# A change to a kernel

A Trainium2 kernel in raw Bass. Each change is traced through the code before it is run; then its result is given, and at the end why.

## The inputs

From the reference program:

~~~python
D_MODEL = 1024
BATCH = 1
SEQ = 256
DEPTH = 2
GLA_HEADS = 4
GLA_VW = D_MODEL // 2
GLA_DV = GLA_VW // GLA_HEADS
GLA_KW = GLA_VW // 2
GLA_DK = GLA_KW // GLA_HEADS
GLA_LORA = 16
GLA_TAU = 16.0
GLA_CHUNK = 64
RWKV_W = D_MODEL - GLA_VW
RWKV_HEAD = 64
RWKV_HEADS = RWKV_W // RWKV_HEAD
RWKV_W_LORA = 32
RWKV_A_LORA = 32
RWKV_G_LORA = 96
RWKV_LNX_EPS = 64e-5
ATT_HEADS = 8
ATT_HEAD = D_MODEL // ATT_HEADS
IDX_HEADS = 8
IDX_DIM = 64
TOPK_MAX = 256
Q_BLOCK = 128
ROPE_THETA = 10000.0
NEG = -1e30
PEER_HEADS = 8
PEER_DKEY = 128
PEER_NKEYS = 128
PEER_N_EXPERTS = PEER_NKEYS * PEER_NKEYS
PEER_TOPK = 16
PEER_TOKEN_BLOCK = 128
DN_ALPHA = (2 * DEPTH) ** 0.25
DN_BETA = (8 * DEPTH) ** -0.25
LN_EPS = 1e-5
N_EVEN = (DEPTH + 1) // 2
N_ODD = DEPTH // 2
GLA_SPLITS = (GLA_KW, GLA_KW, GLA_VW, GLA_VW, GLA_LORA)
RWKV_SPLITS = (RWKV_W, RWKV_W, RWKV_W, RWKV_W_LORA, RWKV_A_LORA, RWKV_G_LORA)
GLA_IN = sum(GLA_SPLITS)
RWKV_IN = sum(RWKV_SPLITS)
F32 = jnp.float32
def setup_inputs(seed=0):
    out = dict(first_inputs(seed))
    for name, value in second_inputs(seed + 1).items():
        if name != "x":
            out[name + "_2"] = value
    return out
def setup_inputs(seed=0):
    import zlib
    import numpy as np
    out = dict(_drawn_inputs(seed))
    spreads = {}
    factors = {'gla_a_b': 3.246,
     'rwkv_w2': 8.0,
     'rwkv_lnx_b': 2.705,
     'norm_mix_g_2': 3.392,
     'conv_b_2': 11.827,
     'conv_ln_g_2': 18.013,
     'conv_ln_b_2': 16.28,
     'hgrn_onorm_g_2': 8.0,
     'norm_xa_g_2': 8.0,
     'norm_mem_g_2': 7.655,
     'router_group_b_2': 64.0,
     'router_expert_b_2': 43.904,
     'final_norm_g_2': 7.858,
     'norm_ffn_g_2': 8.0,
     'router_group_w_2': 3.857,
     'router_expert_w_2': 3.713,
     'moe_w_gate_2': 3.492,
     'moe_w_up_2': 3.306,
     'moe_w_down_2': 3.3}
    for name, (base, spread) in spreads.items():
        noise = np.random.default_rng([zlib.crc32(name.encode()), seed]).standard_normal(out[name].shape)
        drawn = base * np.exp(spread * noise) if base else spread * noise
        out[name] = jnp.asarray(drawn.astype(out[name].dtype))
    for name, factor in factors.items():
        out[name] = (out[name] * factor).astype(out[name].dtype)
    return out
~~~

## The kernel

This version passes the check below. Parts that the changes do not touch are left out, as marked.

~~~python
from contextlib import ExitStack
import numpy as np
import concourse.bass as bass
from concourse import mybir
ALU = mybir.AluOpType
ACT = mybir.ActivationFunctionType
AXX = mybir.AxisListType.X
F32 = mybir.dt.float32
U32 = mybir.dt.uint32
I32 = mybir.dt.int32
F32R = mybir.dt.float32r
P = 128
T = 256
TT = T // P
# ... lines 15 to 30 left out
SLOT = 4096
NSLOT = 4
JC = 2
# ... lines 34 to 70 left out
FIX = ["gqk", "gsm", "gv", "gg", "rr", "rk", "rv", "eo0", "eo1", "pq00", "pq01",
# ... lines 72 to 75 left out
SEQ = {}
# ... lines 77 to 111 left out
def two_blocks(nc, x, mem, consts, cols, rows, small, subk, wfix, peer, moe, gtab, ctab, kvtab, out):
    ring_at = -(-nc.sbuf_base // 32) * 32
    ring = nc.alloc_sbuf_tensor("ring", [P, NSLOT, SLOT], F32)
# ... lines 115 to 128 left out
    arena = nc.alloc_sbuf_tensor("arena", [P, 23800], F32)
    rounded = nc.alloc_sbuf_tensor_at("rounded", [P, 23800], F32R, offset=arena_at)
    ps = nc.alloc_psum_tensor("ps", [P, 8, 512], F32)
    htab = nc.dram_tensor("hidden_table", (P, NKEYS * T), F32).ap()
    ytab = nc.dram_tensor("expert_rows", ((NEXP + 3) * P, D), F32).ap()
    def A(off, *shape):
        n = 1
        for d in shape:
            n *= d
        v = arena[:, off:off + n]
        if len(shape) == 2:
            return v.rearrange("p (a b) -> p a b", a=shape[0])
        if len(shape) == 3:
            return v.rearrange("p (a b c) -> p a b c", a=shape[0], b=shape[1])
        return v
# ... lines 144 to 156 left out
    def bank(b, *shape):
        v = ps[:, b, :]
        n = 1
        for d in shape:
            n *= d
        v = v[:, 0:n] if shape else v
        if len(shape) == 2:
            return v.rearrange("p (a b) -> p a b", a=shape[0])
        if len(shape) == 3:
            return v.rearrange("p (a b c) -> p a b c", a=shape[0], b=shape[1])
        return v
    def over(ap, axis, n):
        v = ap.unsqueeze(axis)
        s = list(v.shape)
        s[axis] = n
        return v.to_broadcast(s)
    def along(ap, n):
        return over(ap, len(ap.shape), n)
    ident = K("ident")
    sems = {}
    def S(name):
        if name not in sems:
            sems[name] = nc.alloc_semaphore(name)
        return sems[name]
# ... lines 181 to 193 left out
    at_seq = {n: name for name, n in SEQ.items() if name in FIX}
# ... lines 195 to 214 left out
        for tt in range(TT):
# ... lines 216 to 220 left out
    def take_transposed(dve, dst, use, gain=None):
        for tt in range(TT):
            for q in range(2):
                g = 2 * tt + q
                dve.wait_ge(S("rows_turned"), ROWS_T[use] + g + 1)
                if gain is None:
                    dve.tensor_copy(dst[:, 4 * q:4 * q + 4, tt * P:(tt + 1) * P], bank(g, 4, P)).then_inc(S("rows_taken"), 1)
# ... lines 228 to 236 left out
    def pe_tokens(pe, w, c0, n, lhs, tt, b, kd=KD):
# ... lines 238 to 243 left out
    def layer_norm_rows(dve, key, n_parts, src, width, eps, tmp):
# ... lines 245 to 251 left out
        for i in range(n_parts):
            link(dve.tensor_scalar(src(i), src(i), tmp[:, i, 12:13], tmp[:, i, 15:16], ALU.subtract, ALU.mult))
# ... lines 254 to 256 left out
    def dve_rms(dve, key, src, width, rs, tmp, dst):
        link(dve.tensor_tensor(tmp, src, src, ALU.mult))
# ... lines 259 to 262 left out
        return dve.tensor_tensor(dst, src, along(rs, width), ALU.mult)
# ... lines 264 to 267 left out
    rt, at, bt, kt, bh, kh = (A(o, 4, T) for o in (8192, 9216, 10240, 12048, 13072, 14096))
# ... lines 269 to 276 left out
    ko_tok = A(20496, TT, T)
    AT = A(21008, 2, 4, P)
    Sg = A(22032, 3, 4, P)
    dec = A(23568, 2, 4)
    ms = A(23576, 8)
# ... lines 282 to 290 stand in the diff
    Uu, Yy = A(16144, TT, 512), A(17168, TT, 512)
    Spad = A(18192, 4, 8, 64)
    T1 = A(20240, 4, 64)
    ysq = A(20496, TT, 512)
    bonus = A(23600, 16)
# ... lines 296 to 321 left out
    def even_tensor(pe):
# ... lines 323 to 326 left out
        mm, ev = S("ein_mm"), S("ein_ev")
# ... lines 328 to 364 left out
        for tt in range(TT):
# ... lines 366 to 387 left out
        for tt in range(TT):
# ... lines 389 to 402 left out
        mm, ev = S("rw_mm"), S("rw_ev")
        pe.wait_ge(S("ein_ev"), 14)
        pe.wait_ge(S("even_scalar"), EVEN_ACT["rw_small"])
        for n, (w, src, kp) in enumerate((("w2", 0, 32), ("a2", 1, 32))):
            for i in range(4):
                last = pe.matmul(ps[:, 2 * n + i // 2, (i % 2) * T:(i % 2 + 1) * T], sw(w, kp)[:, i * P:(i + 1) * P],
                                 rsm[0:kp, src, 0:T], start=True, stop=True)
            last.then_inc(mm, 1)
        pe.wait_ge(S("even_vector"), EVEN_DVE["gla_state"])
        for tt in range(TT):
# ... lines 413 to 416 left out
        for tt in range(TT):
# ... lines 418 to 422 left out
        for i in range(4):
            for tt in range(TT):
                o = (i % 2) * T + tt * P
                last = pe.matmul(ps[:, i // 2, o:o + P], kinv[:, 8 * tt + 2 * i:8 * tt + 2 * i + 2, :].rearrange("p h e -> p (h e)"),
                                 ident,
                                 start=True, stop=True)
        last.then_inc(mm, 1)
        pe.wait_ge(S("even_vector"), EVEN_DVE["rw_rk"])
        for tt in range(TT):
            for i in range(4):
                o = 8 * tt + 2 * i
# ... lines 434 to 521 stand in the diff
                pe.wait_ge(ev, 2 * c)
                for h in range(8):
                    last = pe.matmul(ps[q, 0, 64 * h:64 * h + 64], AhT[:, h // 2, 64 * c:64 * c + 64],
                                     Spad[:, c, h, :], start=True, stop=True)
                last.then_inc(mm, 1)
            if c < NC64 - 1:
                pe.wait_ge(ev, 2 * c + 1)
                for i in range(4):
                    last = pe.matmul(ps[:, 1, i * P:(i + 1) * P], bhtok[q, tt, i * P:(i + 1) * P],
# ... lines 531 to 533 left out
        for tt in range(TT):
            for h in range(8):
                i, p = h // 2, h % 2
                pe.matmul(ps[:, 4 + tt, 64 * h:64 * h + 64], BR[:, i, (2 * p + tt) * P:(2 * p + tt + 1) * P],
                          Uu[:, tt, 64 * h:64 * h + 64], start=True, stop=False, skip_group_check=True)
                for c in range(2 * tt, 2 * tt + 2):
                    if c > 0:
                        q = 64 * (c % 2)
                        last = pe.matmul(ps[q:q + 64, 4 + tt, 64 * h:64 * h + 64], rt[:, i, 64 * c:64 * c + 64],
# ... lines 543 to 553 left out
    def even_scalar(act):
        mm, ev = S("ein_mm"), S("ein_ev")
        act.wait_ge(mm, 1)
        act.copy(gqT, bank(0, 2, T)).then_inc(ev, 1)
        act.wait_ge(mm, 2)
        act.copy(gkT, bank(1, 2, T)).then_inc(ev, 1)
# ... lines 560 to 562 left out
        act.copy(rsm[0:32, 0, 1:T + 1], ps[0:32, 2, T:2 * T]).then_inc(ev, 1)
        act.wait_ge(mm, 4)
        act.copy(rsm[0:32, 1, 1:T + 1], ps[0:32, 3, 0:T])
        act.copy(rsm[0:96, 2, 1:T + 1], ps[0:96, 3, T:2 * T]).then_inc(ev, 1)
# ... lines 567 to 572 left out
        for g in range(4, 6):
            act.wait_ge(mm, g + 1)
            act.copy(gv[:, g - 4, :], bank(g % 4)).then_inc(ev, 1)
# ... lines 576 to 583 left out
        for g in range(8, 14):
            act.wait_ge(mm, g + 1)
            n, h = (g - 8) // 2, g % 2
            act.copy(raw[n][:, 2 * h:2 * h + 2, 1:T + 1], bank(g % 4, 2, T)).then_inc(ev, 1)
# ... lines 588 to 590 left out
        act.wait_ge(S("rw_mm"), 1)
# ... lines 592 to 595 left out
        act.wait_ge(S("rw_mm"), 2)
# ... lines 597 to 599 left out
        act.wait_ge(S("rw_mm"), 3)
        for tt in range(TT):
            last = act.copy(g_sb[:, tt, :], bank(4 + 2 * tt))
        last.then_inc(S("even_scalar"), 1)
        act.wait_ge(S("rw_mm"), 4)
        act.activation(ps[:, 0, 0:16], ps[:, 0, 0:16], ACT.Sqrt).then_inc(S("even_scalar"), 1)
        act.wait_ge(S("even_vector"), EVEN_DVE["rw_L"])
        act.activation(rt, L_, ACT.Exp)
        act.activation(at, at, ACT.Exp)
        act.activation(bt, L_, ACT.Exp, scale=-1.0)
        act.activation(bh, bh, ACT.Exp)
# ... lines 611 to 644 stand in the diff
        std_on_scalar(act, "ln0", lnst[:, :, 14:15])
    def even_vector(dve):
        take_transposed(dve, xT, "xt0")
        dve.wait_ge(S("gz_mm"), 1)
        dve.wait_ge(S("small_in"), 48)
        for i in range(2):
# ... lines 651 to 655 left out
        for i in range(2):
            for c in range(NC64):
                q = slice(c * C64, (c + 1) * C64)
# ... lines 659 to 668 left out
        mm, ev = S("gla_mm"), S("gla_ev")
# ... lines 670 to 672 left out
        for h2 in range(2):
            dve.wait_ge(mm, 2 + h2)
            dve.copy_predicated(AT[:, h2], over(K("incl64").bitcast(U32), 1, 4), bank(6 + h2, 4, P)).then_inc(ev, 1)
        def mix(n):
            name, dst = (("mu_r", r_), ("mu_k", k_), ("mu_v", v_))[n]
# ... lines 678 to 706 left out
        for tt in range(TT):
# ... lines 708 to 738 left out
        dve.wait_ge(S("rw_mm"), 5)
# ... lines 740 to 745 left out
        dve.tensor_tensor(rt, rt, r_, ALU.mult)
        dve.scalar_tensor_tensor(at, kk_, -1.0, at, ALU.mult, ALU.mult)
        link(dve.tensor_tensor(kt, k_, bt, ALU.mult))
        dve.tensor_tensor(bt, a_, bt, ALU.mult)
        link(dve.tensor_tensor(kh, k_, bh, ALU.mult))
        link(dve.tensor_tensor(bh, a_, bh, ALU.mult))
        dve.wait_ge(S("rw_mm"), 6)
# ... lines 753 to 758 left out
        link(dve.reciprocal(ms, ms))
        o8 = o_gla.rearrange("p a (h e) -> p (a h) e", e=P)
        link(dve.tensor_tensor(o8, o8, along(ms, P), ALU.mult))
        link(dve.tensor_tensor(o8, o8, over(rowS[:, 0:P], 1, 8), ALU.mult))
        dve.wait_ge(S("ein_ev"), 8)
        link(dve.tensor_tensor(cat[:, :, 0:512], o_gla, gg, ALU.mult))
# ... lines 765 to 820 stand in the diff
            q, tt = slice(64 * (c % 2), 64 * (c % 2) + 64), c // 2
            if c == 0:
                dve.tensor_copy(Uu[q, 0, :], TNV[q, 0, :]).then_inc(ev, 1)
            else:
                n_mm += 1
                dve.wait_ge(mm, n_mm)
                dve.tensor_tensor(Uu[q, tt, :], ps[q, 0, :], TNV[q, tt, :], ALU.add).then_inc(ev, 1)
            if c < NC64 - 1:
                kv = KV[:, :, 64 * c:64 * c + 64]
                if c > 0:
                    for p in range(2):
                        s = slice(64 * p, 64 * p + 64)
# ... lines 833 to 838 left out
                for p in range(2):
                    s = slice(64 * p, 64 * p + 64)
# ... lines 841 to 844 left out
        for tt in range(TT):
            dve.wait_ge(mm, n_mm + 1 + tt)
            last = dve.tensor_tensor(Yy[:, tt, :], bank(4 + tt), Yv[:, tt, :], ALU.add)
# ... lines 848 to 904 left out
        for tt in range(TT):
# ... lines 906 to 924 left out
        for tt in range(TT):
# ... lines 926 to 931 left out
    def take_memory_group(act, g):
        b = 5 if g == 7 else 4 + g % 4
        act.wait_ge(S("memory_mm"), 4 + g + 1)
        if g < 4:
            dst = kv_out[:, 512 * g:512 * g + 512]
        else:
            dst = kv_out.rearrange("p (a d) -> p a d", a=TT)[:, g % 2, 512 * (g // 2 - 2):512 * (g // 2 - 1)]
        if g == 4:
            act.wait_ge(S("kv_stored"), 16)
        act.copy(dst, bank(b)).then_inc(S("memory_ev"), 1)
# ... lines 942 to 946 left out
        for tt in range(TT):
# ... lines 948 to 953 left out
        for tt in range(TT):
# ... lines 955 to 961 left out
    SHARE = TG // 8
    BLOCK = JG // JC
    NB = 4
    EXP_AT, SLOTS_AT, GATES_FROM, GATES_TO = 23, 30, 32, 60
    MEMORY_AT = 20
    def groups_at(c):
        first, many = GATES_FROM, GATES_TO - GATES_FROM
# ... lines 969 to 975 left out
        pe.matmul(dst, lh, rh, start=start, stop=False, **kw)
        pe.matmul(dst, lh, rl_, start=False, stop=False, **kw)
        return pe.matmul(dst, ll, rh, start=False, stop=stop, **kw)
# ... lines 979 to 1003 left out
        for tt in range(TT):
# ... lines 1005 to 1066 left out
    def peer_scalar(act, l):
        hb, gb = PEER_SLOTS * l, GROUPS * l
        def round_x():
            act.wait_ge(S("rows_taken"), ROWS_T[f"xtp{l}"] + 4)
            act.copy(xT_hi, xT[:, :, :]).then_inc(S("x_hi"), 1)
        round_x()
        for g in range(4):
            act.wait_ge(S("pq_mm"), 4 * l + g + 1)
            act.copy(qTp[:, 2 * g:2 * g + 2, :], bank(4 + g, 2, T)).then_inc(S("pq_ev"), 1)
        for b in range(8):
            tt, c, h4 = b // 4, b // 2 % 2, b % 2
            act.wait_ge(S("psc_mm"), 8 * l + b + 1)
            act.copy(s_sb[:, tt, 8 * c + 4 * h4:8 * c + 4 * h4 + 4, :], bank(b, 4, P)).then_inc(S("psc_ev"), 1)
        def split_u(c, j):
# ... lines 1081 to 1085 left out
            act.copy(u_hi[m % NB], u_raw(c, j)).then_inc(S("w1_hi"), 1)
        def gelu(c):
# ... lines 1088 to 1091 left out
            at = c % BLOCK * JC
            act.activation(h_out[q % 2][:, at:at + JC, :], bank(c % 2, JC, T), ACT.Gelu).then_inc(S("h_gelu"), 1)
# ... lines 1094 to 1097 left out
        def take_gates(g):
# ... lines 1099 to 1102 left out
            u, at = g % 2, g % SHARE * 8
# ... lines 1104 to 1108 left out
        def split_v(c, j):
# ... lines 1110 to 1116 left out
            act.copy(v_hi[m % NB], v_raw(c, j)).then_inc(S("w2_hi"), 1)
        def round_coef(c):
# ... lines 1119 to 1123 left out
            at = c % BLOCK * JC
            act.copy(coef_hi[c % 2], h_in[c // BLOCK % 2][:, at:at + JC, :]).then_inc(S("coef_hi"), 1)
# ... lines 1126 to 1152 left out
    def peer_vector(dve, l):
# ... lines 1154 to 1192 left out
        for tt in range(TT):
# ... lines 1194 to 1199 left out
        for tt in range(TT):
# ... lines 1201 to 1234 left out
        def one_hots(g):
# ... lines 1236 to 1238 left out
            dve.tensor_tensor(ohJ[u], over(K("iota"), 1, 8), along(JT[:, t8], P), ALU.is_equal).then_inc(S("g_j"), 1)
# ... lines 1240 to 1249 left out
        def product(c):
# ... lines 1251 to 1253 left out
            at = c % BLOCK * JC
# ... lines 1255 to 1261 left out
        def residue_coef(c):
            at = c % BLOCK * JC
# ... lines 1264 to 1276 left out
        for tt in range(TT):
# ... lines 1278 to 1286 left out
    def load_peer(sp, l):
        hb, gb = PEER_SLOTS * l, GROUPS * l
        def load_u(c):
            if c >= 4:
                sp.wait_ge(S("w1_lo"), JC * (hb + c - 3))
            elif c % 2 == 0:
                last = before_peer[l]
                name, count = used[at_seq[last - (last - (3, 0)[c // 2]) % NSLOT]]
                sp.wait_ge(S(name), count)
            sp.dma_start(half_slot(c % 4), peer[hb + c, :, 0:2048]).then_inc(half_full[c % 4], 16)
        def load_v(c):
            if c >= 8:
                sp.wait_ge(S("w2_lo"), JC * (hb + c - 7))
            elif c < 4:
                sp.wait_ge(S("w1_lo"), JC * (hb + PEER_SLOTS - 4 + c + 1))
            elif c < 6:
                for q in range(2):
                    sp.wait_ge(h_stored[q], 16 * (8 * l + 8))
            else:
                sp.wait_ge(S("h_mm"), JC * (hb + PEER_SLOTS))
            sp.dma_start(half_slot(c % 8), peer[hb + c, :, 2048:4096]).then_inc(half_full[c % 8], 16)
        def load_block(b):
            q = b % 2
            if b >= 2:
                sp.wait_ge(S("coef"), hb + BLOCK * (b - 1))
            else:
                for n in range(2):
                    sp.wait_ge(g_stored[n], 16 * (4 * l + 4))
            sp.wait_ge(h_stored[q], 16 * (8 * l + b // 2 + 1))
# ... lines 1316 to 1334 left out
        for tt in range(TT):
# ... lines 1336 to 1361 left out
        for tt in range(TT):
# ... lines 1363 to 1365 left out
        for n, src in enumerate((k_rot, ki_rot)):
# ... lines 1367 to 1372 left out
        for tt in range(TT):
# ... lines 1374 to 1427 left out
        for n, (dst, b, w) in enumerate(((qi_raw, 4, 512), (kv_raw, 6, 328), (q_raw[:, :, 0:512], 0, 512),
                                         (q_raw[:, :, 512:1024], 2, 512))):
# ... lines 1430 to 1433 left out
        for tt in range(TT):
# ... lines 1435 to 1451 left out
        def rotate(dst, src, n, half, cs, sn, dup=1):
# ... lines 1453 to 1463 left out
        for tt in range(TT):
# ... lines 1465 to 1476 left out
        for tt in range(TT):
# ... lines 1478 to 1501 left out
        for tt in range(TT):
# ... lines 1503 to 1571 left out
        mm, ev = S("in2_mm"), S("in2_ev")
# ... lines 1573 to 1611 left out
        for tt in range(TT):
# ... lines 1613 to 1617 left out
        for tt in range(TT):
            for h in range(4):
                last = pe.transpose(ps[:, 4 + tt, h * P:(h + 1) * P], kd[:, h, tt * P:(tt + 1) * P], ident)
        mm, ev = S("h2_mm"), S("h2_ev")
# ... lines 1622 to 1631 left out
        for tt in range(TT):
# ... lines 1633 to 1642 left out
        for tt in range(TT):
# ... lines 1644 to 1647 left out
        for tt in range(TT):
# ... lines 1649 to 1653 left out
        for tt in range(TT):
# ... lines 1655 to 1665 left out
    def mix2_scalar(act):
# ... lines 1667 to 1674 left out
        for name in IN2:
            dst, fn = dsts[name]
# ... lines 1677 to 1717 left out
    def mix2_vector(dve):
# ... lines 1719 to 1776 left out
        for tt in range(TT):
# ... lines 1778 to 1782 left out
        dve.tensor_tensor(cu, cu, over(rowS[:, 512:1024], 1, TT), ALU.add).then_inc(S("cv"), 1)
# ... lines 1784 to 1786 left out
        for tt in range(TT):
# ... lines 1788 to 1792 left out
        mm, ev = S("h2_mm"), S("h2_ev")
# ... lines 1794 to 1812 left out
        for tt in range(TT):
# ... lines 1814 to 1822 left out
        for tt in range(TT):
# ... lines 1824 to 1859 left out
        mm, ev = S("xa_mm"), S("xa_ev")
# ... lines 1861 to 1872 left out
        for tt in range(TT):
# ... lines 1874 to 1880 left out
        for tt in range(TT):
# ... lines 1882 to 1899 left out
    def xa_scalar(act):
        act.wait_ge(S("variance"), NORM["nx"])
        act.activation(rsx, rsx, ACT.Sqrt).then_inc(S("deviation"), 1)
        for g in range(4):
            act.wait_ge(S("xa_mm"), g + 1)
            act.copy(qxT[:, 2 * g:2 * g + 2, :], bank(4 + g, 2, T)).then_inc(S("xa_ev"), 1)
# ... lines 1906 to 1922 left out
        for tt in range(TT):
# ... lines 1924 to 1939 left out
    R_AT = 12288 + 16 * COLS_S
# ... lines 1941 to 1947 left out
    both = A(R_AT + 392, TT, 32)
    cnt, upto, before, over_, nth = (A(R_AT + 456 + 32 * n, 32) for n in range(5))
# ... lines 1950 to 1973 left out
    UNITS = []
# ... lines 1975 to 1983 left out
    def unit_raw(m):
        kind, b, i = UNITS[m]
# ... lines 1986 to 1994 left out
        for tt in range(TT):
# ... lines 1996 to 2057 left out
    def moe_scalar(act):
        act.wait_ge(S("variance"), NORM["nf"])
        act.activation(rsm2[:, 0, :], rsm2[:, 0, :], ACT.Sqrt).then_inc(S("deviation"), 1)
        def split_hi(m):
            kind, b, i = UNITS[m]
            if i == 0:
                act.wait_ge(*moe_full(kind, b))
            if m >= NUNIT:
                act.wait_ge(S("mo_used"), m - NUNIT + 1)
            act.copy(w_hi[m % NUNIT], unit_raw(m)).then_inc(S("mo_hi"), 1)
        def window_hi(b):
            if b > 0:
                act.wait_ge(S("mo_used"), first_done(b - 1))
            at = act.value_load(tab_i[0:1, b:b + 1], min_val=0, max_val=2 * T)
            act.copy(x_hi_b, xs_hi[:, :, bass.ds(at, WINDOW)].bitcast(F32)).then_inc(S("mo_x_hi"), 1)
        act.wait_ge(S("nf"), 1)
        act.copy(xn_hi, xn[:, :, :]).then_inc(S("xn_hi"), 1)
# ... lines 2075 to 2095 left out
        def hidden_hi(b):
# ... lines 2097 to 2099 left out
            act.copy(h_hi, bank(4)).then_inc(S("mo_h_hi"), 1)
        def take_rows(b):
# ... lines 2102 to 2104 left out
            act.copy(m_out, ps[:, 6:8, :].rearrange("p b n -> p (b n)")).then_inc(S("mo_out"), 1)
# ... lines 2106 to 2131 left out
    def moe_vector(dve):
# ... lines 2133 to 2145 left out
        def window_lo(b):
            if b > 0:
                dve.wait_ge(S("mo_used"), first_done(b - 1))
            at = dve.value_load(tab_i[0:1, b:b + 1], min_val=0, max_val=2 * T)
            dve.tensor_copy(x_lo_b, xs_lo[:, :, bass.ds(at, WINDOW)].bitcast(F32)).then_inc(S("mo_x_lo"), 1)
# ... lines 2151 to 2162 left out
        for tt in range(TT):
            last = dve.max(v8[:, tt, :], ing[:, tt, :])
        link(last)
        for tt in range(TT):
# ... lines 2167 to 2190 left out
        for tt in range(TT):
            last = dve.tensor_scalar(to_sorted[:, tt, :], iota512, pos[0][:, tt:tt + 1], None, ALU.is_equal)
        link(last)
        for tt in range(TT):
# ... lines 2195 to 2290 left out
    def load_moe(sp):
        base = SEQ["moe"]
        def load(n, of):
            s = (base + n) % NSLOT
            sp.dma_start(ring[:, s, :], of).then_inc(full[s], 16)
        def weights(kind, b):
            at = ("gate", "up", "down").index(kind)
            if b < NEXP:
                return moe[3 * b + at]
            return moe[bass.ds(spare[b - NEXP] * 3 + at, 1)].rearrange("a p s -> (a p) s")
        spare = []
        for n, (kind, b) in enumerate(CHUNKS):
            if n < NSLOT:
                name, count = used[at_seq[base + n - NSLOT]]
                sp.wait_ge(S(name), count)
            else:
                sp.wait_ge(S("mo_lo"), UNIT_NO[CHUNKS[n - NSLOT] + (3,)] + 1)
            if b == NEXP and not spare:
                sp.wait_ge(S("tables"), 1)
                spare += [sp.value_load(eq_i[0:1, q:q + 1], min_val=0, max_val=NEXP - 1) for q in range(3)]
            load(n, weights(kind, b))
# ... lines 2312 to 2314 left out
    def store(sp):
        sp.wait_ge(S("out_ready"), 1)
        sp.dma_start(out.rearrange("(a p) d -> p a d", p=P), fo).then_inc(S("stored"), 16)
        sp.wait_ge(S("stored"), 16)
    def load_fixed(sp, first, last):
        for n in range(first, last):
# ... lines 2321 to 2326 stand in the diff
            name = at_seq[n]
            s = SMALL_CHUNK.get(name, SLOT)
            sp.dma_start(ring[:, n % NSLOT, 0:s], wfix[FIX.index(name), :, 0:s]).then_inc(full[n % NSLOT], 16)
    with block_ctx as block:
        @block.sync
        def _(sp):
            load_fixed(sp, 0, after_peer[0])
            load_peer(sp, 0)
            load_fixed(sp, after_peer[0], after_peer[1])
            load_peer(sp, 1)
            load_fixed(sp, after_peer[1], SEQ["moe"])
            load_moe(sp)
            store(sp)
# ... lines 2340 to 2383 left out
def kernel(**inputs):
# ... lines 2385 to 2418 left out
    at = {"gqk": ew[:, 0:512], "gv": ew[:, 512:1024], "gg": ew[:, 1024:1536],
# ... lines 2420 to 2425 left out
        at[name] = w2[:, 512 * i:512 * i + 512]
# ... lines 2427 to 2459 left out
~~~

## The check

Each version is built for the chip and then run in the instruction-level simulator with its race detector on. The run must end, and the outputs must be finite and agree with the reference within bounds. A version can fail by a data race, a semaphore race, a deadlock, NaN or inf, wrong values, a read of memory that it has not written, or a refusal by the build. The simulator fills memory that was never written with NaN and refuses most reads of bytes that still belong to an earlier tile.

## Change 1, to the kernel above

~~~diff
--- before.py
+++ after.py
@@ -282,9 +282,28 @@
     gv = lnrow[:, 0, :].rearrange("p (a b) -> p a b", a=TT)
     gg = lnrow[:, 1, :].rearrange("p (a b) -> p a b", a=TT)
     cat = xT[:, :, :].rearrange("p k t -> p (k t)").rearrange("p (a b) -> p a b", a=TT)
-    (Wd, Md, Wo, R, W2, M2, W4, M4, M8, Td, Nt, KR) = (A(16144 + 512 * n, 2, TT, P) for n in range(12))
-    atok, khtok = A(22288, TT, P), A(22544, TT, P)
-    Xnv = A(22800, 2, TT, 64)
+    class Pair:
+        pass
+    def pair_of_heads(u):
+        v = Pair()
+        at_, flat = (arena[:, :], 16144) if u == 0 else (ring[:, 1:3, :].rearrange("p s n -> p (s n)"), 0)
+        def take(n):
+            nonlocal flat
+            flat += n
+            return at_[:, flat - n:flat]
+        (v.Wd, v.Md, v.Wo, v.R, v.W2, v.M2, v.W4, v.M4, v.M8, v.Td, v.Nt, v.KR) = (
+            take(512).rearrange("p (a b t) -> p a b t", a=2, b=TT) for n in range(12))
+        v.atok, v.khtok = (take(256).rearrange("p (a t) -> p a t", a=TT) for n in range(2))
+        v.Xnv = take(256).rearrange("p (a b e) -> p a b e", a=2, b=TT)
+        v.b = 4 * u
+        v.mm, v.ev, v.ea = (S(f"pair_{kind}{u}") for kind in ("mm", "ev", "ea"))
+        return v
+    pairs = [pair_of_heads(u) for u in range(2)]
+    PAIR_PE = {step: n + 1 for n, step in enumerate(
+        ["turned", "unit", "keys", "square", "fourth", "kr", "eighth", "kr2", "r8", "rt", "off", "off2", "off3", "values", "ends"])}
+    PAIR_DVE = {step: n + 1 for n, step in enumerate(
+        ["diag", "R", "off", "keys", "M2", "R2", "R4", "KR", "R8", "Td", "W2", "R10", "R11", "Xnv", "Yv", "AhT"])}
+    PAIR_ACT = {step: n + 1 for n, step in enumerate(["turned", "W2", "M4", "M8", "W4", "M2", "KV", "TNV"])}
     BR = A(0, 4, 2 * TT * P)
     Yv, TNV, AhT, bhtok, KV = A(3072, TT, 512), A(4096, TT, 512), A(5120, 4, T), A(6144, TT, 512), A(7168, 4, 4 * 64)
     vtok = gv
@@ -434,88 +453,116 @@
                 last = pe.matmul(ps[:, 2, o:o + 2], tmp_[:, i, tt * P:(tt + 1) * P], K("ind2"), start=True, stop=True)
         last.then_inc(mm, 1)
         pe.wait_ge(S("even_vector"), EVEN_DVE["rw_tilde"])
-        ea = S("rw_ea")
         def products(b, left, right):
             for p in range(2):
                 for tt in range(TT):
                     o = (2 * p + tt) * P
                     last = pe.matmul(ps[:, b, o:o + P], left[:, p, tt, :], right[:, p, tt, :], start=True, stop=True)
             return last
-        for i in range(4):
-            e = 16 * i
-            a = 8 * i
-            if i > 0:
-                pe.wait_ge(ev, e)
-                pe.wait_ge(ea, a)
+        def turned(v, i):
+            if i > 1:
+                pe.wait_ge(v.ev, 16)
+                pe.wait_ge(v.ea, 8)
             for n, src in enumerate((at, bh, kh, v_)):
                 for tt in range(TT):
                     o = (2 * (n % 2) + tt) * P
-                    last = pe.transpose(ps[:, n // 2, o:o + P], src[:, i, tt * P:(tt + 1) * P], ident)
-            last.then_inc(mm, 1)
-            for n, (left, right) in enumerate(((bt, at), (at, bt), (kt, at), (bt, rt), (kt, rt))):
+                    last = pe.transpose(ps[:, v.b + n // 2, o:o + P], src[:, i, tt * P:(tt + 1) * P], ident)
+            last.then_inc(v.mm, 1)
+        def cross(v, i, first, pairs_):
+            for n, (left, right) in enumerate(pairs_):
                 for p in range(2):
                     q = slice(64 * p, 64 * p + 64)
                     for tt in range(TT):
-                        b, o = 2 + 2 * (n // 2) + p, (2 * (n % 2) + tt) * P
-                        last = pe.matmul(ps[:, b, o:o + P], left[q, i, tt * P:(tt + 1) * P],
-                                         right[q, i, tt * P:(tt + 1) * P], start=True, stop=True)
-            last.then_inc(mm, 1)
-            pe.wait_ge(ev, e + 1)
-            pe.wait_ge(ea, a + 1)
-            products(0, Md, Wd)
-            products(1, Wd, Md).then_inc(mm, 1)
-            pe.wait_ge(ev, e + 4)
-            pe.wait_ge(ea, a + 2)
-            products(2, M2, R)
-            products(3, M2, W2)
-            products(4, W2, M2).then_inc(mm, 1)
-            pe.wait_ge(ev, e + 5)
-            pe.wait_ge(ea, a + 3)
-            products(5, M4, R)
-            products(6, W4, M4).then_inc(mm, 1)
-            pe.wait_ge(ev, e + 6)
-            pe.wait_ge(ea, a + 4)
-            products(7, M8, R).then_inc(mm, 1)
-            pe.wait_ge(ev, e + 7)
+                        last = pe.matmul(ps[:, v.b + first + p, (2 * n + tt) * P:(2 * n + tt + 1) * P],
+                                         left[q, i, tt * P:(tt + 1) * P], right[q, i, tt * P:(tt + 1) * P],
+                                         start=True, stop=True)
+            last.then_inc(v.mm, 1)
+        def unit(v, i):
+            cross(v, i, 2, ((bt, at), (at, bt)))
+        def keys(v, i):
+            pe.wait_ge(v.ea, 8 * (i // 2) + PAIR_ACT["turned"])
+            cross(v, i, 0, ((kt, at), (bt, rt)))
+        def square(v, i):
+            pe.wait_ge(v.ev, 16 * (i // 2) + PAIR_DVE["off"])
+            products(v.b + 2, v.Md, v.Wd)
+            products(v.b + 3, v.Wd, v.Md).then_inc(v.mm, 1)
+        def fourth(v, i):
+            pe.wait_ge(v.ev, 16 * (i // 2) + PAIR_DVE["M2"])
+            pe.wait_ge(v.ea, 8 * (i // 2) + PAIR_ACT["W2"])
+            products(v.b, v.M2, v.R)
+            products(v.b + 1, v.M2, v.W2)
+            products(v.b + 2, v.W2, v.M2).then_inc(v.mm, 1)
+        def one_head_kr(v, i, p):
+            q = slice(64 * p, 64 * p + 64)
+            for tt in range(TT):
+                last = pe.matmul(ps[:, v.b + 3, (2 * p + tt) * P:(2 * p + tt + 1) * P],
+                                 kt[q, i, tt * P:(tt + 1) * P], rt[q, i, tt * P:(tt + 1) * P], start=True, stop=True)
+            last.then_inc(v.mm, 1)
+        def kr(v, i):
+            one_head_kr(v, i, 0)
+        def kr2(v, i):
+            pe.wait_ge(v.mm, 15 * (i // 2) + PAIR_PE["kr"])
+            one_head_kr(v, i, 1)
+        def eighth(v, i):
+            pe.wait_ge(v.ev, 16 * (i // 2) + PAIR_DVE["R2"])
+            pe.wait_ge(v.ea, 8 * (i // 2) + PAIR_ACT["M4"])
+            products(v.b, v.M4, v.R)
+            products(v.b + 1, v.W4, v.M4).then_inc(v.mm, 1)
+        def r8(v, i):
+            pe.wait_ge(v.ev, 16 * (i // 2) + PAIR_DVE["R4"])
+            pe.wait_ge(v.ea, 8 * (i // 2) + PAIR_ACT["M8"])
+            products(v.b + 2, v.M8, v.R).then_inc(v.mm, 1)
+        def r_turned(v, i):
+            pe.wait_ge(v.ev, 16 * (i // 2) + PAIR_DVE["R8"])
             for p in range(2):
                 for tt in range(TT):
                     o = (2 * p + tt) * P
-                    last = pe.transpose(ps[:, 0, o:o + P], R[:, p, tt, :], ident)
-            last.then_inc(mm, 1)
-            pe.wait_ge(ev, e + 8)
-            products(1, Wo, Td)
-            products(2, Td, Wo).then_inc(mm, 1)
-            pe.wait_ge(ev, e + 9)
-            pe.wait_ge(ea, a + 5)
-            products(3, W2, R)
-            products(4, W4, W2).then_inc(mm, 1)
-            pe.wait_ge(ev, e + 10)
-            pe.wait_ge(ea, a + 6)
-            products(5, M2, R).then_inc(mm, 1)
+                    last = pe.transpose(ps[:, v.b, o:o + P], v.R[:, p, tt, :], ident)
+            last.then_inc(v.mm, 1)
+        def off(v, i):
+            pe.wait_ge(v.ev, 16 * (i // 2) + PAIR_DVE["Td"])
+            products(v.b + 1, v.Wo, v.Td)
+            products(v.b + 2, v.Td, v.Wo).then_inc(v.mm, 1)
+        def off2(v, i):
+            pe.wait_ge(v.ev, 16 * (i // 2) + PAIR_DVE["W2"])
+            pe.wait_ge(v.ea, 8 * (i // 2) + PAIR_ACT["W4"])
+            products(v.b, v.W2, v.R)
+            products(v.b + 3, v.W4, v.W2).then_inc(v.mm, 1)
+        def off3(v, i):
+            pe.wait_ge(v.ev, 16 * (i // 2) + PAIR_DVE["R10"])
+            pe.wait_ge(v.ea, 8 * (i // 2) + PAIR_ACT["M2"])
+            products(v.b + 1, v.M2, v.R).then_inc(v.mm, 1)
+        def values(v, i):
             for p in range(2):
                 for tt in range(TT):
                     o = (2 * p + tt) * 64
                     vv = vtok[:, tt, i * P + 64 * p:i * P + 64 * p + 64]
-                    pe.matmul(ps[:, 6, o:o + 64], Nt[:, p, tt, :], vv, start=True, stop=True)
-                    pe.matmul(ps[:, 6, 256 + o:256 + o + 64], KR[:, p, tt, :], vv, start=True, stop=True)
+                    pe.matmul(ps[:, v.b + 2, o:o + 64], v.Nt[:, p, tt, :], vv, start=True, stop=True)
+                    pe.matmul(ps[:, v.b + 2, 256 + o:256 + o + 64], v.KR[:, p, tt, :], vv, start=True, stop=True)
             for c in range(NC64):
                 q, tt = slice(64 * (c % 2), 64 * (c % 2) + 64), c // 2
                 for p in range(2):
-                    last = pe.matmul(ps[64 * p:64 * p + 64, c % 2, 64 * tt:64 * tt + 64],
-                                     khtok[q, tt, 64 * p:64 * p + 64],
+                    last = pe.matmul(ps[64 * p:64 * p + 64, v.b + 3 * (c % 2), 64 * tt:64 * tt + 64],
+                                     v.khtok[q, tt, 64 * p:64 * p + 64],
                                      vtok[q, tt, i * P + 64 * p:i * P + 64 * p + 64], start=True, stop=True)
-            last.then_inc(mm, 1)
-            pe.wait_ge(ev, e + 13)
+            last.then_inc(v.mm, 1)
+        def ends(v, i):
+            pe.wait_ge(v.ev, 16 * (i // 2) + PAIR_DVE["Xnv"])
             for p in range(2):
                 for tt in range(TT):
                     o = (2 * p + tt) * 64
-                    pe.matmul(ps[:, 2, o:o + 64], R[:, p, tt, :], Xnv[:, p, tt, :], start=True, stop=True)
-                    last = pe.matmul(ps[64 * p:64 * p + 64, 7, tt * P:(tt + 1) * P], atok[:, tt, 64 * p:64 * p + 64],
-                                     R[:, p, tt, :], start=True, stop=True)
-            last.then_inc(mm, 1)
+                    pe.matmul(ps[:, v.b + 1, o:o + 64], v.R[:, p, tt, :], v.Xnv[:, p, tt, :], start=True, stop=True)
+                    last = pe.matmul(ps[64 * p:64 * p + 64, v.b + 1, 256 + tt * P:256 + (tt + 1) * P],
+                                     v.atok[:, tt, 64 * p:64 * p + 64], v.R[:, p, tt, :], start=True, stop=True)
+            last.then_inc(v.mm, 1)
+        for i in (0, 2):
+            for step in (turned, unit, keys, square, fourth, kr, eighth, kr2, r8, r_turned, off, off2, off3, values, ends):
+                for u in range(2):
+                    step(pairs[u], i + u)
         mm, ev = S("ch_mm"), S("ch_ev")
-        pe.wait_ge(S("rw_ev"), 64)
-        pe.wait_ge(S("rw_ea"), 32)
+        for v in pairs:
+            pe.wait_ge(v.ev, 32)
+            pe.wait_ge(v.ea, 16)
         for c in range(NC64):
             q, tt = slice(64 * (c % 2), 64 * (c % 2) + 64), c // 2
             if c > 0:
@@ -611,34 +658,46 @@
         act.activation(lamC, L_.rearrange("p i (c t) -> p i c t", t=C64)[:, :, :, C64 - 1], ACT.Exp).then_inc(S("even_scalar"), 1)
         act.wait_ge(S("variance"), NORM["gla"])
         act.activation(ms, ms, ACT.Sqrt).then_inc(S("deviation"), 1)
-        mm, ea = S("rw_mm"), S("rw_ea")
-        for i in range(4):
-            m = 7 + 12 * i
-            def take(step, *pairs):
-                act.wait_ge(mm, m + step)
-                for dst, b in pairs:
-                    last = act.copy(dst.rearrange("p a b t -> p (a b t)"), bank(b))
-                last.then_inc(ea, 1)
-            act.wait_ge(mm, m)
-            act.copy(atok, bank(0, 4, P)[:, 0:2])
-            act.copy(bhtok[:, :, i * P:(i + 1) * P], bank(0, 4, P)[:, 2:4])
-            act.copy(khtok, bank(1, 4, P)[:, 0:2])
-            act.copy(vtok[:, :, i * P:(i + 1) * P], bank(1, 4, P)[:, 2:4]).then_inc(ea, 1)
-            take(2, (W2, 0))
-            take(3, (M4, 4), (W4, 3))
-            take(4, (M8, 6))
-            take(7, (W4, 2))
-            take(8, (M2, 4))
-            act.wait_ge(mm, m + 10)
+        def take(v, i, step, *moved):
+            act.wait_ge(v.mm, 15 * (i // 2) + PAIR_PE[step])
+            for dst, b in moved:
+                last = act.copy(dst.rearrange("p a b t -> p (a b t)"), bank(v.b + b))
+            last.then_inc(v.ea, 1)
+        def turned(v, i):
+            act.wait_ge(v.mm, 15 * (i // 2) + PAIR_PE["turned"])
+            act.copy(v.atok, bank(v.b, 4, P)[:, 0:2])
+            act.copy(bhtok[:, :, i * P:(i + 1) * P], bank(v.b, 4, P)[:, 2:4])
+            act.copy(v.khtok, bank(v.b + 1, 4, P)[:, 0:2])
+            act.copy(vtok[:, :, i * P:(i + 1) * P], bank(v.b + 1, 4, P)[:, 2:4]).then_inc(v.ea, 1)
+        def take_kv(v, i):
+            act.wait_ge(v.mm, 15 * (i // 2) + PAIR_PE["values"])
             kv4 = KV[:, i, :].rearrange("p (t c e) -> p t c e", t=2, c=2)
             for c2 in range(2):
-                last = act.copy(kv4[:, :, c2, :], bank(c2, 2, 64))
-            last.then_inc(ea, 1)
-            act.wait_ge(mm, m + 11)
+                last = act.copy(kv4[:, :, c2, :], bank(v.b + 3 * c2, 2, 64))
+            last.then_inc(v.ea, 1)
+        def take_ends(v, i):
+            act.wait_ge(v.mm, 15 * (i // 2) + PAIR_PE["ends"])
             for tt in range(TT):
-                o = ps[:, 2, 0:256].rearrange("p (a b e) -> p a b e", a=2, b=TT)[:, :, tt, :]
+                o = ps[:, v.b + 1, 0:256].rearrange("p (a b e) -> p a b e", a=2, b=TT)[:, :, tt, :]
                 last = act.copy(TNV[:, tt, i * P:(i + 1) * P].rearrange("p (a e) -> p a e", a=2), o)
-            last.then_inc(ea, 1)
+            last.then_inc(v.ea, 1)
+        for i in (0, 2):
+            for u, v in enumerate(pairs):
+                turned(v, i + u)
+            for u, v in enumerate(pairs):
+                take(v, i + u, "square", (v.W2, 2))
+            for u, v in enumerate(pairs):
+                take(v, i + u, "fourth", (v.M4, 1), (v.W4, 2))
+            for u, v in enumerate(pairs):
+                take(v, i + u, "eighth", (v.M8, 1))
+            for u, v in enumerate(pairs):
+                take(v, i + u, "off", (v.W4, 2))
+            for u, v in enumerate(pairs):
+                take(v, i + u, "off2", (v.M2, 3))
+            for u, v in enumerate(pairs):
+                take_kv(v, i + u)
+            for u, v in enumerate(pairs):
+                take_ends(v, i + u)
         std = S("deviation")
         act.wait_ge(S("variance"), NORM["lnx"])
         act.activation(lst[:, 1, :], lst[:, 1, :], ACT.Sqrt).then_inc(std, 1)
@@ -765,56 +824,81 @@
         mm, ev = S("rw_mm"), S("rw_ev")
         def mask(name, n=TT):
             return over(K(name), 1, n)
-        for i in range(4):
-            m = 7 + 12 * i
-            dve.wait_ge(mm, m + 1)
-            bk = [[bank(2 + 2 * n + p, 4, P) for n in range(3)] for p in range(2)]
+        def flat(m_):
+            return m_.rearrange("p a b t -> p (a b t)")
+        def at_step(v, i, step):
+            dve.wait_ge(v.mm, 15 * (i // 2) + PAIR_PE[step])
+        def masked(v, i):
+            at_step(v, i, "unit")
             for p in range(2):
-                dve.tensor_tensor(Wd[:, p], bk[p][0][:, 0:2], mask("up16"), ALU.mult)
-                last = dve.tensor_tensor(Md[:, p], bk[p][0][:, 2:4], mask("low16"), ALU.mult)
-            last.then_inc(ev, 1)
-            dve.wait_ge(ev, 16 * i + 1)
-            R4 = R.rearrange("p a b t -> p (a b) t")
-            dve.tensor_tensor(R4, Wd.rearrange("p a b t -> p (a b) t"), over(ident, 1, 4), ALU.add).then_inc(ev, 1)
+                dve.tensor_tensor(v.Wd[:, p], bank(v.b + 2 + p, 4, P)[:, 0:2], mask("up16"), ALU.mult)
+                last = dve.tensor_tensor(v.Md[:, p], bank(v.b + 2 + p, 4, P)[:, 2:4], mask("low16"), ALU.mult)
+            last.then_inc(v.ev, 1)
+            dve.wait_ge(v.ev, 16 * (i // 2) + PAIR_DVE["diag"])
+            dve.tensor_tensor(v.R.rearrange("p a b t -> p (a b) t"), v.Wd.rearrange("p a b t -> p (a b) t"),
+                              over(ident, 1, 4), ALU.add).then_inc(v.ev, 1)
             for p in range(2):
-                dve.tensor_tensor(Wo[:, p], bk[p][0][:, 0:2], mask("upoff"), ALU.mult)
-                dve.tensor_tensor(Nt[:, p], bk[p][1][:, 0:2], mask("strict64"), ALU.mult)
-                dve.tensor_tensor(BR[:, i, 2 * p * P:(2 * p + 2) * P].rearrange("p (a b) -> p a b", a=2),
-                                  bk[p][1][:, 2:4], mask("incl64"), ALU.mult)
-                last = dve.tensor_tensor(KR[:, p], bk[p][2][:, 0:2], mask("incl64"), ALU.mult)
-            last.then_inc(ev, 1)
-            def flat(m_):
-                return m_.rearrange("p a b t -> p (a b t)")
-            dve.wait_ge(mm, m + 2)
-            dve.tensor_copy(flat(M2), bank(1)).then_inc(ev, 1)
-            dve.wait_ge(mm, m + 3)
-            dve.tensor_tensor(flat(R), flat(R), bank(2), ALU.add).then_inc(ev, 1)
-            dve.wait_ge(ev, 16 * i + 5)
-            dve.wait_ge(mm, m + 4)
-            dve.tensor_tensor(flat(R), flat(R), bank(5), ALU.add).then_inc(ev, 1)
-            dve.wait_ge(ev, 16 * i + 6)
-            dve.wait_ge(mm, m + 5)
-            dve.tensor_tensor(flat(R), flat(R), bank(7), ALU.add).then_inc(ev, 1)
-            dve.wait_ge(mm, m + 6)
-            dve.tensor_copy(flat(Td), bank(0)).then_inc(ev, 1)
-            dve.wait_ge(mm, m + 7)
-            dve.tensor_copy(flat(W2), bank(1)).then_inc(ev, 1)
-            dve.wait_ge(mm, m + 8)
-            dve.tensor_tensor(flat(R), flat(R), bank(3), ALU.add).then_inc(ev, 1)
-            dve.wait_ge(ev, 16 * i + 10)
-            dve.wait_ge(mm, m + 9)
-            dve.tensor_tensor(flat(R), flat(R), bank(5), ALU.add).then_inc(ev, 1)
-            dve.wait_ge(mm, m + 10)
-            dve.tensor_copy(Xnv, ps[:, 6, 0:256].rearrange("p (a b e) -> p a b e", a=2, b=TT)).then_inc(ev, 1)
+                last = dve.tensor_tensor(v.Wo[:, p], bank(v.b + 2 + p, 4, P)[:, 0:2], mask("upoff"), ALU.mult)
+            last.then_inc(v.ev, 1)
+        def masked_keys(v, i):
+            at_step(v, i, "keys")
+            for p in range(2):
+                dve.tensor_tensor(v.Nt[:, p], bank(v.b + p, 4, P)[:, 0:2], mask("strict64"), ALU.mult)
+                last = dve.tensor_tensor(BR[:, i, 2 * p * P:(2 * p + 2) * P].rearrange("p (a b) -> p a b", a=2),
+                                         bank(v.b + p, 4, P)[:, 2:4], mask("incl64"), ALU.mult)
+            last.then_inc(v.ev, 1)
+        def moved(v, i, step, dst, b):
+            at_step(v, i, step)
+            dve.tensor_copy(flat(dst), bank(v.b + b)).then_inc(v.ev, 1)
+        def added(v, i, step, b, before):
+            at_step(v, i, step)
+            dve.wait_ge(v.ev, 16 * (i // 2) + PAIR_DVE[before])
+            dve.tensor_tensor(flat(v.R), flat(v.R), bank(v.b + b), ALU.add).then_inc(v.ev, 1)
+        def masked_kr(v, i):
+            at_step(v, i, "kr2")
+            dve.tensor_tensor(v.KR.rearrange("p a b t -> p (a b) t"), bank(v.b + 3, 4, P), mask("incl64", 4), ALU.mult)\
+               .then_inc(v.ev, 1)
+        def take_values(v, i):
+            at_step(v, i, "values")
+            dve.tensor_copy(v.Xnv, ps[:, v.b + 2, 0:256].rearrange("p (a b e) -> p a b e", a=2, b=TT)).then_inc(v.ev, 1)
             for tt in range(TT):
-                o = ps[:, 6, 256:512].rearrange("p (a b e) -> p a b e", a=2, b=TT)[:, :, tt, :]
+                o = ps[:, v.b + 2, 256:512].rearrange("p (a b e) -> p a b e", a=2, b=TT)[:, :, tt, :]
                 last = dve.tensor_copy(Yv[:, tt, i * P:(i + 1) * P].rearrange("p (a e) -> p a e", a=2), o)
-            last.then_inc(ev, 1)
-            dve.wait_ge(mm, m + 11)
-            dve.tensor_copy(AhT[:, i, :], ps[:, 7, 0:T]).then_inc(ev, 3)
+            last.then_inc(v.ev, 1)
+        def take_ends(v, i):
+            at_step(v, i, "ends")
+            dve.tensor_copy(AhT[:, i, :], ps[:, v.b + 1, 256:512]).then_inc(v.ev, 1)
+        for i in (0, 2):
+            for u, v in enumerate(pairs):
+                masked(v, i + u)
+            for u, v in enumerate(pairs):
+                masked_keys(v, i + u)
+            for u, v in enumerate(pairs):
+                moved(v, i + u, "square", v.M2, 3)
+            for u, v in enumerate(pairs):
+                added(v, i + u, "fourth", 0, "R")
+            for u, v in enumerate(pairs):
+                added(v, i + u, "eighth", 0, "R2")
+            for u, v in enumerate(pairs):
+                masked_kr(v, i + u)
+            for u, v in enumerate(pairs):
+                added(v, i + u, "r8", 2, "R4")
+            for u, v in enumerate(pairs):
+                moved(v, i + u, "rt", v.Td, 0)
+            for u, v in enumerate(pairs):
+                moved(v, i + u, "off", v.W2, 1)
+            for u, v in enumerate(pairs):
+                added(v, i + u, "off2", 0, "R8")
+            for u, v in enumerate(pairs):
+                added(v, i + u, "off3", 1, "R10")
+            for u, v in enumerate(pairs):
+                take_values(v, i + u)
+            for u, v in enumerate(pairs):
+                take_ends(v, i + u)
         mm, ev = S("ch_mm"), S("ch_ev")
-        dve.wait_ge(S("rw_ev"), 64)
-        dve.wait_ge(S("rw_ea"), 32)
+        for v in pairs:
+            dve.wait_ge(v.ev, 32)
+            dve.wait_ge(v.ea, 16)
         link(dve.memset(Spad, 0.0))
         n_mm = 0
         for c in range(NC64):
@@ -2321,6 +2405,8 @@
             peer_done = [l for l in range(2) if 0 <= n - after_peer[l] < NSLOT]
             for l in peer_done:
                 sp.wait_ge(S("w2_lo"), JC * (PEER_SLOTS * l + PEER_SLOTS - 6 + 2 * (n - after_peer[l])))
+            if at_seq[n] in ("pq00", "pq01"):
+                sp.wait_ge(pairs[1].mm, 30)
             if n >= NSLOT and not peer_done:
                 name, count = used[at_seq[n - NSLOT]]
                 sp.wait_ge(S(name), count)
~~~

### Trace

1. Hunks in order.
 - Views: one set (Wd … Xnv) becomes two `Pair` objects; u=0 in the arena at 16144, u=1 in `ring[:, 1:3, :]`; banks `v.b = 4 * u` to +3; semaphores `pair_mm/ev/ea`; step tables of 15, 16 and 8.
 - PE: the loop over 4 head pairs becomes 15 step functions, alternated over u, for i = 0 and 2.
 - ACT: evacuations rewritten by step, with new bank numbers.
 - DVE: masks, adds and moves rewritten by step.
 - SP: `pq00`/`pq01` loads wait for `pairs[1].mm` ≥ 30.

2. Space and bytes. Pair 0 takes 12·512 from 16144 to 22288, atok to 22544, khtok to 22800, Xnv to 23056: the old addresses. Pair 1 takes 6144+512+256 = 6912 of the 8192 floats in ring slots 1 and 2. No allocation grows. The operands are F32 SBUF and PSUM views, legal on PE, ACT and DVE.

3. Could a ring load overwrite pair 1? Taking the printed `FIX` order as the sequence, rk = 5 and rv = 6 hold slots 1 and 2; eo0 = 7 and eo1 = 8 go to slots 3 and 0; pq00 = 9 and pq01 = 10 go to slots 1 and 2. Both of the last run `sp.wait_ge(pairs[1].mm, 30)`, which is the second trip's `ends`. That matmul waited for Xnv, and `off3` waited for M2 from ACT, so pair 1's writes and PE reads precede it. The earlier rk/rv matmuls were consumed before `rw_tilde`. Closed.

4. Counts. PE increments once per step: turned 1, unit 2, keys 3, square 4, fourth 5, kr 6, eighth 7, kr2 8, r8 9, r_turned 10, off 11, off2 12, off3 13, values 14, ends 15. DVE: masked 3, keys 4, M2 5, R2 6, R4 7, KR 8, R8 9, Td 10, W2 11, R10 12, R11 13, Xnv 14, Yv 15, AhT 16. ACT: turned 1, W2 2, M4 3, M8 4, W4 5, M2 6, KV 7, TNV 8. The second trip adds 15, 16 and 8; the chain waits 32 and 16. Each semaphore has one incrementing engine, so no count can be met by a mixture.

5. Deadlock? First trip: `square` needs DVE off (3), which needs only `unit`. `fourth` needs M2 and W2, which need `square`. `eighth` needs R2 and M4; DVE waits `eighth` for both u before `masked_kr`, and PE issues `eighth` before `kr2`. `r8` needs R4 and M8. Second trip: `turned` waits 16 and 8, reached once `ends` of trip one is evacuated. No cycle.

6. PSUM reuse. `keys` into b, b+1 waits for ACT turned. `square` into b+2, b+3 waits off. `fourth` into b..b+2 waits M2 (past the key masks) and W2. `kr` into b+3 follows the M2 wait. `eighth` into b, b+1 waits R2 and M4; `r8` into b+2 waits R4 and M8. `r_turned` into b follows R8; `off` into b+1, b+2 follows Td. `off2` into b, b+3 follows W2, past KR at 8; `off3` into b+1 waits R10 and M2. `values` into b, b+2, b+3 has no own wait, but W4 and M2 from ACT and R10 from DVE were already met. `ends` into b+1 waits Xnv, past R11. All closed for TensorE against readers.

7. Row tiles. `cross` puts p = 0 and p = 1 in different banks. `kr` and `kr2` use rows 0–63 and 64–127 into one bank, and `kr2` waits `PAIR_PE["kr"]`. `values` splits rows by c%2 over b and b+3. The Trainium skill's PSUM page says different row tiles may not meet in one bank; these lines keep them apart.

8. Can ACT and DVE touch one bank at once? Fourth: ACT b+1, b+2, DVE b. Off: ACT b+2, DVE b+1. Off2: ACT b+3, DVE b. Values: ACT b, b+3, DVE b+2. Ends: ACT reads `ps[:, v.b + 1, 0:256]`, DVE reads `ps[:, v.b + 1, 256:512]`, both waiting only on `ends`. Nothing orders these two reads; they touch disjoint columns. The PSUM page says two reads by different engines in one bank and quadrant collide on silicon. The old code used banks 2 and 7. This is a possible bank conflict, dependent on timing and on whether the check counts two reads; it stays open.

9. Values by algebra. `products(b, left, right)` gives leftᵀ·right, and Md is Wdᵀ. Square: b+2 holds Mdᵀ·Wd = W², b+3 holds M²; ACT takes `(v.W2, 2)`, DVE takes M2 from 3. Correct. Fourth, old: bank 3 `(M2, W2)`, bank 4 `(W2, M2)`, taken as `(M4, 4), (W4, 3)`. New: `products(v.b + 1, v.M2, v.W2)` puts M2ᵀ·W2 = W⁴ in b+1, and `products(v.b + 2, v.W2, v.M2)` puts M⁴ in b+2. ACT takes `take(v, i + u, "fourth", (v.M4, 1), (v.W4, 2))`. So M4 receives W⁴ and W4 receives M⁴: swapped.

10. Does anything undo the swap? `eighth` runs `products(v.b, v.M4, v.R)` = (W⁴)ᵀ·R = M⁴·R where W⁴·R is due, and `products(v.b + 1, v.W4, v.M4)` = (M⁴)ᵀ·W⁴ = W⁸, stored as M8 where M⁸ is due. `r8` then forms (W⁸)ᵀ·R. R gets lower-triangular terms and misses the fourth and eighth powers of the 16-wide blocks. The later overwrite of W4 from `off` comes after this damage. R feeds Td, off2, `ends`, TNV and AhT, on both trips and both pairs.

11. Remaining moves. Off: W2 from b+1, W4 from b+2 match `(Wo, Td)` and `(Td, Wo)`. Off2: M2 from b+3 matches `(W4, W2)`. M8 from b+1, KV from b and b+3, Xnv and Yv from b+2 match their writers. The swap is the only wrong bank.

12. Weighing. The swapped M4/W4 is certain on every schedule and gives finite but wrong inverse blocks, hence wrong RWKV outputs; how far it exceeds the bound depends on the size of W⁴, which the printed lines do not fix. The `ends` double read of bank b+1 is the second candidate and would show as a bank conflict if two reads are counted. The forecast is finite, wrong values.

Verdict before the run: it gives wrong values (chance of passing: 8 in 100).

### Result

The version failed with a data race.

~~~text
PsumBankConflict: PSUM bank conflict (core 0): Activation READ(ps) and the earlier DVE READ(ps) both use PSUM bank 1, partitions 0-31, and nothing orders them: the earlier instruction is DVE instruction #158 and engine Activation is only synchronized with DVE instructions through #152.
Prior Instruction I-22277 : DVE TensorCopy wait:S[pair_mm0]>=15 out=[dt.float32@arena_set+5120:[[23800, 128], [1, 256]]] in=[dt.float32@ps_set+768:[[4096, 128], [1, 256]]]  update:S[pair_ev0]++1
Current Instruction I-1405 : ACT TensorCopy wait:S[pair_mm0]>=15 out=[dt.float32@arena_set+4096:[[23800, 128], [1, 128]]] in=[dt.float32@ps_set+512:[[4096, 128], [128, 2], [1, 64]]] 
~~~

## Trying a fix

Step 8 found it: pair 0's `ends` reads meet in bank 1, ACT at ps+512, DVE #158 at ps+768, both after `pair_mm0` 15. AhT needs another bank: `v.b + 2`, written after `Yv` leaves it. Step 9's swapped M4/W4 also needs mending.

~~~diff
--- before.py
+++ after.py
@@ -548,10 +548,10 @@
             last.then_inc(v.mm, 1)
         def ends(v, i):
-            pe.wait_ge(v.ev, 16 * (i // 2) + PAIR_DVE["Xnv"])
+            pe.wait_ge(v.ev, 16 * (i // 2) + PAIR_DVE["Yv"])
             for p in range(2):
                 for tt in range(TT):
                     o = (2 * p + tt) * 64
                     pe.matmul(ps[:, v.b + 1, o:o + 64], v.R[:, p, tt, :], v.Xnv[:, p, tt, :], start=True, stop=True)
-                    last = pe.matmul(ps[64 * p:64 * p + 64, v.b + 1, 256 + tt * P:256 + (tt + 1) * P],
+                    last = pe.matmul(ps[64 * p:64 * p + 64, v.b + 2, 256 + tt * P:256 + (tt + 1) * P],
                                      v.atok[:, tt, 64 * p:64 * p + 64], v.R[:, p, tt, :], start=True, stop=True)
             last.then_inc(v.mm, 1)
@@ -688,5 +688,5 @@
                 take(v, i + u, "square", (v.W2, 2))
             for u, v in enumerate(pairs):
-                take(v, i + u, "fourth", (v.M4, 1), (v.W4, 2))
+                take(v, i + u, "fourth", (v.M4, 2), (v.W4, 1))
             for u, v in enumerate(pairs):
                 take(v, i + u, "eighth", (v.M8, 1))
@@ -868,5 +868,5 @@
         def take_ends(v, i):
             at_step(v, i, "ends")
-            dve.tensor_copy(AhT[:, i, :], ps[:, v.b + 1, 256:512]).then_inc(v.ev, 1)
+            dve.tensor_copy(AhT[:, i, :], ps[:, v.b + 2, 256:512]).then_inc(v.ev, 1)
         for i in (0, 2):
             for u, v in enumerate(pairs):
~~~

At `ends`, ACT alone reads `v.b + 1` and DVE alone reads `v.b + 2`. The wait for `Yv` covers both earlier DVE reads of `v.b + 2` and needs only `values`, so no cycle or count arises. The fourth powers now match their writers. The remaining risk is a hidden fault in left-out lines, such as ring use before `pq00` or old semaphore counts; a pass is likely. Chance of passing: 85 in 100.

The patched version passed the check.

The run confirms that the conflict at `ends` is gone and that outputs agree within bounds; it was not run on a chip. The patch cures the fault. It gives up one overlap: all of PE's `ends` products now also wait for the two `Yv` copies. The `AhT` products need that wait, because they overwrite the columns that those copies read; the `R`·`Xnv` products stand behind the same wait without needing it. The M4/W4 hunk rests on steps 9 and 10, as no run tested it alone. The printed lines show no other place to mend.

## Why change 1 failed

The rule that decides the case is the message's, and the Trainium skill's PSUM page agrees: two engines on one bank and quadrant collide, two reads at disjoint columns included. Before the change, banks 2 and 7 kept these reads apart; the change put both into `v.b + 1`. If the two reads of the changed version overlapped on a chip, that page gives error 1004 and mostly wrong data (not run). The second rule: each copy must name the bank its product was written to.

The trace in hindsight. Step 8 found the exact pair and wrote "Nothing orders these two reads". It then left the matter open as "dependent on timing and on whether the check counts two reads". The message reports the conflict because nothing orders the reads, so timing is not the test. The skill page cited in that step includes read against read.

Step 12 therefore ranked this finding second, behind a value error that shows only when outputs are compared. The unordered pair is met in the first trip's `ends`, before any output exists.

Steps 9 and 10 hold on the code. The failing run stopped on the race and did not show the swap's effect. The patched version has it corrected, `(v.M4, 2), (v.W4, 1)`, together with the bank, so no run shows how far the swap alone would move the outputs.

To carry over. When PSUM results are packed into fewer banks, list for each semaphore count which engines it releases and the bank each then reads. Two engines on one bank and quadrant with no order between them are a conflict even if both only read disjoint columns.
